# A change to a kernel

A Trainium2 kernel in raw Bass for eight cores. Each change is traced through the code before it is run; then its result is given, and at the end why.

## The inputs

From the reference program:

~~~python
D_MODEL = 1024
BATCH = 1
SEQ = 512
DEPTH = 1
HEAD_DIM = 64
ROPE_THETA = 10000.0
EPS = 1e-6
SWA_Q_HEADS = 8
SWA_KV_HEADS = 2
SWA_WINDOW = 128
SWA_BLOCK = 128
MOBA_HEADS = 8
MOBA_BLOCK = 256
MOBA_TOPK = 3
MOBA_Q_CHUNK = 16
GLA_HEADS = 4
GLA_DK = 64
GLA_DV = 128
GLA_GATE_RANK = 16
GLA_TAU = 16.0
GLA_CHUNK = 64
N_BRANCH = 3
SWA_WIDTH = SWA_Q_HEADS * HEAD_DIM
MOBA_WIDTH = MOBA_HEADS * HEAD_DIM
GLA_WIDTH = GLA_HEADS * GLA_DV
D_FF = -(-8 * D_MODEL // (3 * 256)) * 256
IN_SIZES = (
    SWA_Q_HEADS * HEAD_DIM, SWA_KV_HEADS * HEAD_DIM, SWA_KV_HEADS * HEAD_DIM,
    MOBA_HEADS * HEAD_DIM, MOBA_HEADS * HEAD_DIM, MOBA_HEADS * HEAD_DIM,
    GLA_HEADS * GLA_DK, GLA_HEADS * GLA_DK, GLA_HEADS * GLA_DV,
    GLA_GATE_RANK, GLA_HEADS * GLA_DV,
    N_BRANCH * D_MODEL,
)
D_IN = sum(IN_SIZES)
kernel_name = "hybrid_swa_moba_gla_block"
_drawn_inputs = setup_inputs
def setup_inputs(seed: int = 0) -> dict:
    key = jax.random.key(seed)
    ks = jax.random.split(key, 24)
    f32 = jnp.float32
    nrm = lambda k, shape, scale: jax.random.normal(k, shape, f32) * scale
    gain = lambda k, shape: 1.0 + 0.05 * jax.random.normal(k, shape, f32)
    return {
        "x": nrm(ks[0], (BATCH, SEQ, D_MODEL), 1.0),
        "positions": jnp.broadcast_to(jnp.arange(SEQ, dtype=jnp.int32), (BATCH, SEQ)),
        "attn_norm": gain(ks[1], (DEPTH, D_MODEL)),
        "w_in": nrm(ks[2], (DEPTH, D_MODEL, D_IN), D_MODEL ** -0.5),
        "swa_q_norm": gain(ks[3], (DEPTH, HEAD_DIM)),
        "swa_k_norm": gain(ks[4], (DEPTH, HEAD_DIM)),
        "swa_sinks": nrm(ks[5], (DEPTH, SWA_Q_HEADS), 0.5),
        "moba_q_norm": gain(ks[6], (DEPTH, HEAD_DIM)),
        "moba_k_norm": gain(ks[7], (DEPTH, HEAD_DIM)),
        "gla_w_alpha": nrm(ks[8], (DEPTH, GLA_GATE_RANK, GLA_HEADS * GLA_DK), GLA_GATE_RANK ** -0.5),
        "gla_b_alpha": nrm(ks[9], (DEPTH, GLA_HEADS * GLA_DK), 0.1),
        "gla_out_norm": gain(ks[10], (DEPTH, GLA_DV)),
        "w_branch_swa": nrm(ks[11], (DEPTH, SWA_WIDTH, D_MODEL), SWA_WIDTH ** -0.5),
        "w_branch_moba": nrm(ks[12], (DEPTH, MOBA_WIDTH, D_MODEL), MOBA_WIDTH ** -0.5),
        "w_branch_gla": nrm(ks[13], (DEPTH, GLA_WIDTH, D_MODEL), GLA_WIDTH ** -0.5),
        "w_out": nrm(ks[14], (DEPTH, D_MODEL, D_MODEL), D_MODEL ** -0.5),
        "ffn_norm": gain(ks[15], (DEPTH, D_MODEL)),
        "w_ffn_gate": nrm(ks[16], (DEPTH, D_MODEL, D_FF), D_MODEL ** -0.5),
        "w_ffn_up": nrm(ks[17], (DEPTH, D_MODEL, D_FF), D_MODEL ** -0.5),
        "w_ffn_down": nrm(ks[18], (DEPTH, D_FF, D_MODEL), D_FF ** -0.5),
    }
def setup_inputs(seed=0):
    import zlib
    import numpy as np
    out = dict(_drawn_inputs(seed))
    spreads = {}
    factors = {'swa_q_norm': 8.0,
     'swa_k_norm': 8.0,
     'swa_sinks': 200.0,
     'moba_q_norm': 8.0,
     'moba_k_norm': 8.0,
     'gla_b_alpha': 3.664,
     'gla_out_norm': 2.91}
    for name, (base, spread) in spreads.items():
        noise = np.random.default_rng([zlib.crc32(name.encode()), seed]).standard_normal(out[name].shape)
        drawn = base * np.exp(spread * noise) if base else spread * noise
        out[name] = __import__('jax').numpy.asarray(drawn.astype(out[name].dtype))
    for name, factor in factors.items():
        out[name] = (out[name] * factor).astype(out[name].dtype)
    return out
~~~

## The kernel

This version passes the check below. Parts that the changes do not touch are left out, as marked.

~~~python
from contextlib import ExitStack
import numpy as np
import concourse.bass as bass
from concourse import mybir
F32 = mybir.dt.float32
F32R = mybir.dt.float32r
BF16 = mybir.dt.bfloat16
I32 = mybir.dt.int32
ALU = mybir.AluOpType
ACT = mybir.ActivationFunctionType
AX_X = mybir.AxisListType.X
NCORES = 8
P = 128
D = 1024
S = 512
OWN = S // NCORES
T = S // P
K = D // P
HD = 64
HEADS = 8
KV = 2
PAIRS = HEADS // 2
GH, GDK, GDV = 4, 64, 128
GK = GH * GDK
RANK = 16
F = 2816
FH = F // 2
FK = F // P
WIN = 2 * P
EPS = 1e-6
NEG = -1e30
PAST = S - OWN
C_QA, C_KA, C_VA, C_QB, C_KB, C_VB = 0, 512, 640, 768, 1280, 1792
C_QG, C_KG, C_VG, C_LOW, C_R, C_GATE = 2304, 2560, 2816, 3328, 3344, 3856
KGA_W = GK + RANK
PANELS = [("kga", K, KGA_W, 4, 2), ("kb", K, 512, 4, 2), ("q", K, 1024, 0, 2), ("gate0", K, 1024, 0, 2),
# ... lines 37 to 40 left out
FW = [512, 512, FH - 1024]
# ... lines 42 to 44 left out
CHUNK = 8192
SLOTS = 11
MORE_SLOTS = [("rope", ("gate1", 2)), ("keys_T", ("gate1", 4)), ("linear_values", ("gate2", 4)), ("decays", ("gate2", 4)),
              ("first_rests", ("vb", 0)), ("first_rows", ("vb", 0)), ("last_rests", ("vb", K - 1)),
              ("last_rows", ("vb", K - 1)), ("probabilities", ("br2", 2))]
MORE_SLOT = {}
ALL_SLOTS = SLOTS
# ... lines 52 to 54 left out
CHUNKS = []
AT = {}
STEP = {}
DONE = {}
CHUNK_STEP = []
# ... lines 60 to 76 left out
STREAM = _off
KV_STEPS = [(name, k, w) for name, kt, w, blocks, _ in PANELS if blocks for k in range(kt)]
KV_AT = {(name, k): n for n, (name, k, w) in enumerate(KV_STEPS)}
HI_RING = 4
PLACE = []
AT_ONCE = -1
# ... lines 83 to 90 left out
    _s, _dep = _free.pop(0)
    _uses[_s] += 1
    PLACE.append((_s, _uses[_s], _dep))
XT_AFTER = {0: (1, 2), 1: (3, 4), 2: (5, 6), 3: (7,)}
WARM_UP = 8
COLS = [slice(0, 256), slice(256, 512)]
HALVES_ORDER = [0, 1, 4, 5, 2, 3, 6, 7]
SS_Q = T * HEADS
Q_FG, Q_GQ, Q_GKB, Q_GKA, Q_SINK, Q_GLAG, NQ = 0, 8, 72, 136, 200, 204, 205
def build_layer(nc, x_T, x_own, pos, attn_gain, small_in, w_alpha, key_bias, weights, out):
    ctx = ExitStack()
    with ctx:
        def sem(name):
            return ctx.enter_context(nc.semaphore(name))
        R_RING = 16512
        R_H = R_RING + SLOTS * CHUNK
        R_WHI = R_H + 2 * K * S * 4
        R_ROPE = R_WHI + HI_RING * 2048
        R_LA = R_ROPE + 8192
        R_KB = R_LA + 8192
        R_VG = R_KB + T * 512 * 4
        R_REST = R_VG + T * 512 * 4
        assert K * S * 2 == CHUNK
        def at(name, shape, dt, offset):
            return nc.alloc_sbuf_tensor_at(name, shape, dt, offset=offset)
        R_VB = R_REST
        R_KGA = R_VB + T * 512 * 4
        R_KT = R_KGA + T * GK * 4
# ... lines 119 to 133 left out
        ropa = at("ropa", [P, 2, HEADS, HD], F32, R_ROPE)
        ropb = at("ropb", [P, 2, HEADS, HD], F32, R_ROPE + 4096)
        kmask = at("kmask", [P, S], F32, R_LA)
        la = at("la", [P, T + 2, GK], F32, R_LA)
        sp = at("sp", [P, T, GK], F32, R_LA + 4096)
        ex = at("ex", [P, T, GK], F32, R_LA + 4096)
        ang = at("ang", [P, 3, T + 1, HD // 2], F32, R_LA + 4096)
        turns = at("turns", [P, T + 1, HD // 2], F32, R_LA + 4096 + 1920)
        invf = at("invf", [P, HD // 2], F32, R_LA + 4096 + 2560)
        xT = at("xT", [P, K, S], F32, R_KB)
        kb = at("kb", [P, T, HEADS, HD], F32, R_KB)
        vg = at("vg", [P, T, 512], F32, R_VG)
        off = [R_REST]
        def small(name, shape, dt=F32):
            n = 1
            for v in shape[1:]:
                n *= v
            t = at(name, shape, dt, off[0])
            off[0] += -(-n * (2 if dt == BF16 else 4) // 32) * 32
            return t
# ... lines 154 to 170 left out
        R_KAT = off[0]
        kaT = small("kaT", [P, WIN])
        yaT = at("yaT", [P, PAIRS, OWN], F32, R_KAT)
        R_QT = off[0]
# ... lines 175 to 178 left out
        hO = small("hO", [P, K, OWN])
# ... lines 180 to 184 left out
        R_LOW = off[0]
        alT = small("alT", [P, P])
        low = small("low", [P, T, 32])
        wal = small("wal", [P, GK])
        sr = at("sr", [P, 2 * GDV], F32, R_LOW)
        ycT = at("ycT", [P, GH, OWN], F32, R_LOW + 1024)
        R_CTK = off[0]
        ctk = small("ctk", [P, T, HD])
        stk = small("stk", [P, T, HD])
        tg2 = at("tg2", [P, 512], F32, R_CTK)
        cta = small("cta", [P, 2, HD])
        sta = small("sta", [P, 2, HD])
        ctq = small("ctq", [P, HD])
        stq = small("stq", [P, HD])
        gcol = small("gcol", [P, K])
        posi = small("posi", [P, T + 1], I32)
        posf = small("posf", [P, T + 1])
        sm = small("sm", [P, NQ])
        mask_m = small("mask_m", [P, S], BF16)
        mask_w = small("mask_w", [P, WIN], BF16)
        ident = small("ident", [P, P])
# ... lines 206 to 208 left out
        ones = small("ones", [P, P])
# ... lines 210 to 218 left out
        rr = small("rr", [P, 9])
# ... lines 220 to 225 left out
        qn = qf[:, :].rearrange("p (h d) -> p h d", d=HD)
        PS = ctx.enter_context(nc.psum_tensor("PS", [P, 8, 512], F32))
        w_landed = [sem(f"w_landed{s}") for s in range(ALL_SLOTS)]
        xT_landed = [sem(f"xT_landed{n}") for n in range(K)]
        gain_landed, pos_landed, small_landed = sem("gain_landed"), sem("pos_landed"), sem("small_landed")
        r_ready, r2_ready = sem("r_ready"), sem("r2_ready")
        bias_landed, own_landed = sem("bias_landed"), sem("own_landed")
        out_landed = [sem(f"out_landed{n}") for n in range(2)]
        pe_steps = sem("pe_steps")
        hi_done, lo_done = sem("hi_done"), sem("lo_done")
        act_seq, dve_seq, pool_seq = sem("act_seq"), sem("dve_seq"), sem("pool_seq")
        consts, freqs, ones_set = sem("consts"), sem("freqs"), sem("ones_set")
# ... lines 238 to 265 left out
        BANK = {"q": 0, "gate0": 1, "gate1": 0, "rqg": 4, "gate2": 0, "br0": 4, "br2": 3, "br1": 7, "out": 3,
                "fg0": 4, "fu0": 5, "fg1": 6, "fu1": 7, "fg2": 0, "fu2": 1, "down": 4}
        KV_BANK = {"kga": (0, 1, 2, 3), "kb": (4, 5, 6, 7), "kva": (0, 0), "vg": (6, 7, 1, 5), "vb": (6, 7, 1, 5)}
        PM_BANK = (6, 7, 1, 5)
        PMT_BANK = (3, 0, 2, 4)
        PW_BANK = (2, 3)
        T_BANK = (2, 0)
        BANK2 = {"br1": 5, "out": 6}
        def rows_of(i, h):
            half = h if i < 2 else 1 - h
            return slice(half * OWN, (half + 1) * OWN)
        def slot_of(name, k, c0, c1):
            chunk, first = AT[name, k]
            return ring[PLACE[chunk][0]][:, first + c0:first + c1]
        def lo_of(name, k, w):
            chunk, first = AT[name, k]
            return ring_lo[PLACE[chunk][0]][:, first:first + w]
        def landed(engine, name, k):
            chunk, first = AT[name, k]
            if first == 0:
                s, use, _ = PLACE[chunk]
                engine.wait_ge(w_landed[s], 16 * use)
        @block.sync
        def _(sp_):
            def load_xT(k):
                sp_.dma_start(xT[:, k, :], x_T[k, :, :]).then_inc(xT_landed[k], 16)
            load_xT(0)
            for i, (first, cols) in enumerate(CHUNKS):
                s, use, dep = PLACE[i]
                if dep != AT_ONCE:
                    sp_.wait_ge(pe_steps, CHUNK_STEP[dep])
                if dep == AT["vb", 0][0] and PLACE[i - 1][2] != dep:
                    sp_.dma_start(x_ab[:, :], x_own).then_inc(own_landed, 16)
                src = bass.AP(weights.tensor, first, [[cols, P], [1, cols]])
                sp_.dma_start(ring[s][:, 0:cols], src).then_inc(w_landed[s], 16)
                for k in XT_AFTER.get(i, ()):
                    load_xT(k)
                if i == 5:
                    sp_.dma_start(sm[:, :], small_in).then_inc(small_landed, 16)
                    sp_.dma_start(wal[:, :], w_alpha).then_inc(small_landed, 16)
            for n, c in enumerate(COLS):
                sp_.wait_ge(y_final, n + 1)
                sp_.dma_start(out[:, c], x_ab[:, c]).then_inc(out_landed[n], 16)
            for n in range(2):
                sp_.wait_ge(out_landed[n], 16)
        @block.gpsimd
        def _(pool):
            G = nc.gpsimd
            seq = [0]
            def link(ins):
                seq[0] += 1
                ins.then_inc(pool_seq, 1)
                pool.wait_ge(pool_seq, seq[0])
            def keep(tile, op, base, step, mult, fill):
                n = tile.shape[1]
                return G.affine_select(out=tile, in_=tile, compare_op=op, fill=fill, base=base,
                                       pattern=[[step, n]], channel_multiplier=mult)
            link(G.memset(ident[:, :], 0.0))
            keep(ident[:, :], ALU.not_equal, 0, -1, 1, 1.0).then_inc(consts, 1)
            after, own, past = raw_m[:, 0, :], raw_m[:, 1, :], raw_m[:, 3, :]
            G.memset(raw_m[:, 0:3, :], 1.0)
            G.memset(ctri[:, :], 1.0)
            G.memset(past, 0.0)
            G.memset(am[:, :, :], 0.0)
            link(G.memset(fold[:, :], 0.0))
            keep(after, ALU.is_gt, 0, -1, 1, 0.0)
            keep(own[:, 0:OWN], ALU.is_gt, 0, -1, 1, 0.0)
            keep(own[:, OWN:P], ALU.is_ge, OWN, 1, -1, 0.0)
            for d in (0, OWN, -OWN):
                link(keep(fold[:, :], ALU.not_equal, d, -1, 1, 1.0))
            link(G.memset(past[0:OWN, :], 1.0))
            link(G.memset(own[OWN:P, 0:OWN], 0.0))
            link(G.memset(own[0:OWN, OWN:P], 0.0))
            for h in range(2):
                link(keep(ctri[h * OWN:(h + 1) * OWN, :], ALU.is_ge, 0, 1, -1, 0.0))
            link(G.tensor_copy(identb[:, :], ident[:, :]))
            for n, m in enumerate((after_m, own_m, ones_r, past_m)):
                G.tensor_copy(m[:, :], raw_m[:, n, :])
            G.tensor_copy(cmask[:, :], ctri[:, :]).then_inc(consts, 1)
            pool.wait_ge(consts, 2)
            pool.wait_ge(bias_landed, 16)
            for h in range(2):
                rows = slice(h * OWN, (h + 1) * OWN)
                link(keep(kmask[rows, PAST:S], ALU.is_ge, 0, -1, 1, NEG))
            link(G.tensor_copy(mask_m[:, :], kmask[:, :]))
            for h in range(2):
                rows = slice(h * OWN, (h + 1) * OWN)
                link(keep(kmask[rows, S - WIN:S], ALU.is_gt, S - WIN - PAST + P, 1, -1, NEG))
            G.tensor_copy(mask_w[:, :], kmask[:, S - WIN:S]).then_inc(consts, 1)
        @block.scalar
        def _(act):
            A = nc.scalar.activation
            seq = [0]
            def link(ins):
                seq[0] += 1
                ins.then_inc(act_seq, 1)
                act.wait_ge(act_seq, seq[0])
            act.dma_start(gcol[:, :], attn_gain).then_inc(gain_landed, 16)
            act.dma_start(posi[:, :], pos).then_inc(pos_landed, 16)
            act.dma_start(kmask[:, :], key_bias.to_broadcast([P, S])).then_inc(bias_landed, 16)
            def round_hi(ns):
                for n in ns:
                    name, k, w = KV_STEPS[n]
                    landed(act, name, k)
                    if n >= HI_RING:
                        act.wait_ge(pe_steps, STEP[KV_STEPS[n - HI_RING][:2]])
                    A(whi[n % HI_RING][:, 0:w], slot_of(name, k, 0, w), ACT.Copy).then_inc(hi_done, 1)
            def steps(name):
                return range(KV_AT[name, 0], KV_AT[name, 0] + K)
            act.wait_ge(gain_landed, 16)
            for k in range(K):
                act.wait_ge(xT_landed[k], 16)
                A(hT_h[:, k, :], xT[:, k, :], ACT.Copy, scale=gcol[:, k:k + 1]).then_inc(hT_hi, 1)
                round_hi(steps("kga")[k:k + 1])
            for k in range(K):
                if k % 2 == 0:
                    round_hi(steps("kb")[k // 2:k // 2 + 1])
                sq = sq_a[:, k, :] if k < K // 2 else sq_b[:, k - K // 2, :]
                A(sq, xT[:, k, :], ACT.Square).then_inc(x_squared, 1)
            act.wait_ge(ang_ready, 1)
            A(ang[:, 0:2, :, :], ang[:, 0:2, :, :], ACT.Sin).then_inc(sin_done, 1)
# ... lines 387 to 389 left out
            for t in range(T):
                act.wait_ge(pe_steps, DONE["kb", t])
                A(kb[:, t, :, :], PS[:, KV_BANK["kb"][t], :].rearrange("p (h d) -> p h d", d=HD), ACT.Copy,
                  scale=rr[:, t:t + 1])
                A(kb_sq[:, t, :], PS[:, KV_BANK["kb"][t], :], ACT.Square, scale=rr[:, t:t + 1]).then_inc(kb_out, 1)
            round_hi(steps("kva")[:4])
            act.wait_ge(pe_steps, DONE["q", 0])
            A(qf[:, :], PS[:, 0, :], ACT.Copy, scale=rr[:, 4:5]).then_inc(q_out, 1)
            act.wait_ge(z_read, 1)
            last = A(sp[:, :, :], PS[:, 4:8, 0:GK], ACT.Abs)
            link(last)
            link(A(sp[:, :, :], sp[:, :, :], ACT.Exp, scale=-1.0))
            A(sp[:, :, :], sp[:, :, :], ACT.Ln, bias=1.0).then_inc(soft_done, 1)
            round_hi(steps("kva")[4:])
            act.wait_ge(la_ready, 1)
            A(la_h[:, :, :], la[:, :, :], ACT.Copy).then_inc(la_rounded, 1)
            def gate(b):
                act.wait_ge(pe_steps, DONE[f"gate{b}", 0])
                A(tg[b], PS[:, BANK[f"gate{b}"], :], ACT.Tanh, scale=rr[:, 5:6]).then_inc(gate_out, 1)
            gate(0)
            act.wait_ge(pe_steps, DONE["kva", 1])
            for t in range(2):
                A(kva[:, t, :], PS[:, 0, t * 2 * P:(t + 1) * 2 * P], ACT.Copy,
                  scale=rr[:, T - 2 + t:T - 1 + t]).then_inc(kva_out, 1)
            round_hi(steps("vg")[:4])
            act.wait_ge(pe_steps, DONE["rqg", 0])
            A(sr[:, :], PS[:, 4, 0:2 * GDV], ACT.Tanh, scale=rr[:, 5:6]).then_inc(r_tanh, 1)
            act.wait_ge(sums_done, 1)
            A(qex[0:OWN, :], PS[0:OWN, 5, 0:2 * GDK], ACT.Exp, scale=1 / 16).then_inc(qdecay_out, 1)
# ... lines 419 to 421 left out
            A(ex[0:OWN, 3, :], PS[0:OWN, 3, GK:2 * GK], ACT.Exp, scale=1 / 16)
            A(ex[OWN:P, 3, :], PS[OWN:P, 3, GK:2 * GK], ACT.Exp, scale=-1 / 16).then_inc(decay_done, 1)
            round_hi(steps("vg")[4:])
            for i in range(PAIRS):
                act.wait_ge(kT_T, i + 1)
                A(kT[:, i, :], PS[:, 2 + i % 2, :], ACT.Copy).then_inc(kT_out, 1)
            act.wait_ge(qT_T, 1)
            A(qT[:, :, :], PS[:, 0, :].rearrange("p (i n) -> p i n", i=PAIRS), ACT.Copy).then_inc(qT_out, 1)
            for t in range(T):
                act.wait_ge(pe_steps, DONE["vg", t])
                A(vg[:, t, :], PS[:, KV_BANK["vg"][t], :], ACT.Copy, scale=rr[:, t:t + 1]).then_inc(vg_out, 1)
            act.wait_ge(kdec_ready, 1)
            act.wait_ge(vg_out, T)
            A(vgo[:, :, :], vg[OWN:P, T - 1, :].rearrange("p (i e v) -> p i e v", e=2, v=GDV)[:, :, 0, :],
              ACT.Copy).then_inc(vgo_out, 1)
            round_hi(steps("vb")[:4])
            for n, i in enumerate((0, 2, 1, 3)):
# ... lines 439 to 466 left out
            for i in (0, 2):
                act.wait_ge(pm_T, i + 1)
                A(pmT[:, i, :, :], PS[:, PMT_BANK[i], :].rearrange("p (t n) -> p t n", t=T), ACT.Copy).then_inc(pm_out, 1)
            for t in range(T):
                act.wait_ge(pe_steps, DONE["vb", t])
                A(vb[:, t, :, :], PS[:, KV_BANK["vb"][t], :].rearrange("p (h d) -> p h d", d=HD), ACT.Copy,
                  scale=rr[:, t:t + 1]).then_inc(vb_out, 1)
            for n in range(2):
                act.wait_ge(m_T, n + 1)
                rows = PS[:, T_BANK[n], 0:4 * OWN].rearrange("p (k h n) -> p k h n", h=2, n=OWN)
                for half in range(2):
                    k = 4 * half + 2 * n
                    A(mT[:, k:k + 2, :], rows[:, :, half, :], ACT.Copy, scale=0.5).then_inc(m_out, 1)
            act.wait_ge(x2_ready, 2)
            A(th[:, :], x_ab[:, :], ACT.Square, accum_out=ss[:, 0:1]).then_inc(x2_sq, 1)
            act.wait_ge(r2_ready, 1)
            for g in range(3):
                act.wait_ge(pe_steps, DONE[f"fg{g}", 0])
                if g:
                    act.wait_ge(f_half, g)
                A(th[:, 0:FW[g]], PS[:, BANK[f"fg{g}"], 0:FW[g]], ACT.Tanh, scale=rr[:, 7:8]).then_inc(f_tanh, 1)
        @block.vector
        def _(dve):
            V = nc.vector
            seq = [0]
            def link(ins):
                seq[0] += 1
                ins.then_inc(dve_seq, 1)
                dve.wait_ge(dve_seq, seq[0])
            FACTOR = 64 / 9
            def mean_square(rows, a, n, scale):
                link(V.tensor_scalar(rv[rows, a:n], ss[rows, a:n], FACTOR * scale, FACTOR * EPS, ALU.mult, ALU.add))
            def rsqrt(rows, a, n):
                v, y, u = rv[rows, a:n], ry[rows, a:n], ru[rows, a:n]
                link(V.tensor_scalar(y.bitcast(I32), v.bitcast(I32), 1, None, ALU.logical_shift_right))
                link(V.tensor_scalar(y.bitcast(I32), y.bitcast(I32), -1.0, float(0x5F3759DF), ALU.mult, ALU.add))
                link(V.tensor_tensor(u, y, y, ALU.mult))
                link(V.scalar_tensor_tensor(u, u, -0.5, v, ALU.mult, ALU.mult))
                link(V.scalar_tensor_tensor(y, u, 1.5, y, ALU.add, ALU.mult))
                link(V.tensor_tensor(u, y, y, ALU.mult))
                link(V.tensor_tensor(u, u, v, ALU.mult))
                link(V.scalar_tensor_tensor(u, u, -10 / 3, u, ALU.add, ALU.mult))
                link(V.scalar_tensor_tensor(y, u, 5.0, y, ALU.add, ALU.mult))
            every = slice(0, P)
            half = HD // 2
            V.memset(ones[:, :], 1.0).then_inc(ones_set, 1)
            V.memset(low[:, :, :], 1.0)
            for n in range(half):
                last = V.memset(invf[:, n:n + 1], float(np.float32(10000.0) ** np.float32(-2.0 * n / HD)))
            last.then_inc(freqs, 1)
            def split_lo(ns):
                for n in ns:
                    name, k, w = KV_STEPS[n]
                    dve.wait_ge(hi_done, n + 1)
                    V.tensor_tensor(lo_of(name, k, w), slot_of(name, k, 0, w), whi[n % HI_RING][:, 0:w].bitcast(F32),
                                    ALU.subtract).then_inc(lo_done, 1)
            def steps(name):
                return range(KV_AT[name, 0], KV_AT[name, 0] + K)
            def angles():
                dve.wait_ge(pos_landed, 16)
                dve.wait_ge(freqs, 1)
                link(V.tensor_copy(posf[:, :], posi[:, :]))
                a0 = ang[:, 2, :, :]
                full = [P, T + 1, half]
                link(V.tensor_tensor(a0, posf[:, :].unsqueeze(2).to_broadcast(full),
                                     invf[:, :].unsqueeze(1).to_broadcast(full), ALU.mult))
                magic = 1.5 * 2.0 ** 23
                two_pi = 2.0 * np.pi
                c1 = 6.28125
                c2 = float(np.float32(np.round((two_pi - c1) * 2 ** 22) / 2 ** 22))
                c3 = float(np.float32(two_pi - c1 - c2))
                for n, (turn, shift) in enumerate(((0.25, np.pi / 2), (0.0, 0.0))):
                    r, q = ang[:, n, :, :], turns[:, :, :]
                    link(V.tensor_scalar(q, a0, 1.0 / two_pi, turn, ALU.mult, ALU.add))
                    link(V.tensor_scalar(q, q, magic, None, ALU.add))
                    link(V.tensor_scalar(q, q, magic, None, ALU.subtract))
                    link(V.scalar_tensor_tensor(r, q, -c1, a0, ALU.mult, ALU.add))
                    link(V.scalar_tensor_tensor(r, q, -c2, r, ALU.mult, ALU.add))
                    link(V.scalar_tensor_tensor(r, q, -c3, r, ALU.mult, ALU.add))
                    link(V.tensor_scalar(r, r, float(shift), 3.1415925, ALU.add, ALU.min))
                    last = V.tensor_scalar(r, r, -3.1415925, None, ALU.max)
                    last.then_inc(ang_ready, 1) if n else link(last)
                    split_lo(steps("kb")[2 + n:3 + n])
            def tables():
                dve.wait_ge(small_landed, 32)
                dve.wait_ge(sin_done, 1)
                link(V.tensor_scalar(sm[:, Q_GQ:Q_GQ + HD], sm[:, Q_GQ:Q_GQ + HD], HD ** -0.5, None, ALU.mult))
                V.tensor_scalar(nsink[:, :], sm[:, Q_SINK:Q_SINK + PAIRS], -1.0, None, ALU.mult)
                V.tensor_scalar(sm[:, Q_GLAG:Q_GLAG + 1], sm[:, Q_GLAG:Q_GLAG + 1], 0.5, None, ALU.mult)
                for ct, st_, g, rows in ((ctk[:, :, :], stk[:, :, :], Q_GKB, slice(0, T)),
                                         (cta[:, :, :], sta[:, :, :], Q_GKA, slice(T - 2, T)),
                                         (ctq[:, :].unsqueeze(1), stq[:, :].unsqueeze(1), Q_GQ, slice(T, T + 1))):
                    n = rows.stop - rows.start
                    for h0 in (0, half):
                        gain = sm[:, g + h0:g + h0 + half].unsqueeze(1).to_broadcast([P, n, half])
                        V.tensor_tensor(ct[:, :, h0:h0 + half], ang[:, 0, rows, :], gain, ALU.mult)
                        last = V.tensor_tensor(st_[:, :, h0:h0 + half], ang[:, 1, rows, :], gain, ALU.mult)
                    link(last)
                    last = V.tensor_scalar(st_[:, :, half:HD], st_[:, :, half:HD], -1.0, None, ALU.mult)
                    last.then_inc(tables_done, 1) if g == Q_GQ else link(last)
                dve.wait_ge(tables_done, 1)
            def rope(xs, a, b, ct, st_, n, heads, done, at_=0):
                full = [P, n, heads, HD]
                rs = ry[:, at_:at_ + n * heads].rearrange("p (t h) -> p t h", t=n).unsqueeze(3).to_broadcast(full)
                link(V.tensor_tensor(xs, xs, rs, ALU.mult))
                V.tensor_tensor(a, xs, ct.unsqueeze(2).to_broadcast(full), ALU.mult)
                link(V.tensor_tensor(b, xs, st_.unsqueeze(2).to_broadcast(full), ALU.mult))
                V.tensor_tensor(xs[:, :, :, 0:half], a[:, :, :, 0:half], b[:, :, :, half:HD], ALU.add)
                V.tensor_tensor(xs[:, :, :, half:HD], a[:, :, :, half:HD], b[:, :, :, 0:half],
                                ALU.add).then_inc(done, 1)
            dve.wait_ge(gain_landed, 16)
            for k in range(K):
                dve.wait_ge(hT_hi, k + 1)
                V.scalar_tensor_tensor(hT_l[:, k, :], xT[:, k, :], gcol[:, k:k + 1], hT_h[:, k, :].bitcast(F32),
                                       ALU.mult, ALU.subtract).then_inc(hT_lo, 1)
                split_lo(steps("kga")[k:k + 1])
            V.tensor_tensor(hO[:, :, :], xT[:, :, PAST:S], gcol[:, :].unsqueeze(2).to_broadcast([P, K, OWN]),
                            ALU.mult).then_inc(hO_ready, 1)
            split_lo(steps("kb")[0:2])
            angles()
# ... lines 587 to 596 left out
            V.tensor_scalar(rr[:, 5:6], ry[:, T:T + 1], 0.5, None, ALU.mult)
            V.tensor_scalar(rr[:, 6:7], ry[:, T:T + 1], GDK ** -0.5, None, ALU.mult).then_inc(r_ready, 1)
            dve.wait_ge(r_ready, 1)
            for t in range(T):
                dve.wait_ge(pe_steps, DONE["kga", t])
                V.tensor_scalar(kga[:, t, :], PS[:, t, 0:GK], rr[:, t:t + 1], None, ALU.mult).then_inc(kga_out, 1)
            V.tensor_tensor(low[:, :, 32 - RANK:], PS[:, 0:T, GK:KGA_W],
                            rr[:, 0:T].unsqueeze(2).to_broadcast([P, T, RANK]), ALU.mult).then_inc(kga_out, 1)
            tables()
            dve.wait_ge(low_T, 1)
# ... lines 607 to 612 left out
            dve.wait_ge(z_done, 1)
            V.tensor_scalar(la[:, 0:T, :], PS[:, 4:8, 0:GK], 0.0, None, ALU.min).then_inc(z_read, 1)
            dve.wait_ge(q_out, 1)
            link(V.tensor_tensor(ropa[:, 0, :, :], qn, qn, ALU.mult))
# ... lines 617 to 628 left out
            def rope_keys(n):
                t0 = 2 * n
                rope(kb[:, t0:t0 + 2, :, :], ropa[:, :, :, :], ropb[:, :, :, :], ctk[:, t0:t0 + 2, :],
                     stk[:, t0:t0 + 2, :], 2, HEADS, kb_roped, HEADS * t0)
                dve.wait_ge(kb_roped, n + 1)
# ... lines 634 to 708 left out
            def half_whole(name, n):
                if n == 0:
                    dve.wait_ge(half_done[name], 1)
                    return PS[:, BANK[name], 0:256]
                dve.wait_ge(pe_steps, DONE[name, 0])
                return PS[:, BANK2[name], 0:256]
# ... lines 715 to 753 left out
        def _(pe):
# ... lines 755 to 763 left out
                    def product(j, part):
                        rows = slice(blocks[j] * P, (blocks[j] + 1) * P)
                        c0 = j * w if shared else 0
                        weights_ = lo_of(name, k, w) if part == 2 else whi[n % HI_RING][:, 0:w]
                        return mm(PS[:, KV_BANK[name][j], c0:c0 + w], (hT_l if part == 1 else hT_h)[:, k, rows], weights_,
                                  start=k == 0 and part == 0 and not (shared and j), stop=k == K - 1 and part == 2,
                                  skip_group_check=shared)
                    def wait_for(part):
                        if part == 0:
                            pe.wait_ge(hi_done, n + 1)
                            if rows_hi:
                                pe.wait_ge(rows_hi, k + 1)
                        if part == 1 and rows_lo:
                            pe.wait_ge(rows_lo, k + 1)
                        if part == 2:
                            pe.wait_ge(lo_done, n + 1)
# ... lines 780 to 797 left out
            def pair_panel(name, rowsT, free=None, kt=K, ready=None, ks=None):
                w = next(p[2] for p in PANELS if p[0] == name)
                a = w // 2
                for k in ks or range(kt):
                    landed(pe, name, k)
                    if k == 0 and free:
                        free()
                    if ready:
                        ready(k)
                    lhs = rowsT[:, k, :]
                    mm(PS[0:OWN, BANK[name], 0:a], lhs, slot_of(name, k, 0, a), start=k == 0, stop=k == kt - 1)
                    mm(PS[OWN:P, BANK[name], 0:a], lhs, slot_of(name, k, a, w), start=k == 0,
                       stop=k == kt - 1).then_inc(pe_steps, 1)
            def half_panel(name, rowsT, n, ks, kt=K, ready=None):
                for k in ks:
# ... lines 813 to 821 left out
                    elif k == kt - 1:
                        last.then_inc(half_done[name], 1)
            pe.wait_ge(ones_set, 1)
            for _ in range(WARM_UP):
                mm(PS[:, 7, 0:P], ones[:, :], ones[:, :], start=True, stop=True)
            kv_panel("kga", range(T), rows_hi=hT_hi, rows_lo=hT_lo)
            def sums_of_squares(k):
                if k != 5:
                    return
                pe.wait_ge(sq_added, 1)
                for t in range(T):
                    mm(PS[:, 0, KGA_W + t:KGA_W + t + 1], sq_a[:, 0, t * P:(t + 1) * P], ones[:, 0:1], start=True,
                       stop=True)
                for h in range(2):
                    last = mm(PS[h * OWN:(h + 1) * OWN, 0, KGA_W + T:KGA_W + T + 1], sq_a[:, 0, PAST:S], ones[:, 0:1],
                              start=True, stop=True)
                last.then_inc(x_sums, 1)
# ... lines 839 to 842 left out
            pe.wait_ge(hO_ready, 1)
            pair_panel("q", hO)
            pe.wait_ge(low_out, 1)
            pe.wait_ge(small_landed, 32)
            pe.wait_ge(kb_out, T)
            for t in range(T):
                r = slice(32 * t, 32 * t + 32)
# ... lines 850 to 852 left out
            kv_panel("kva", (T - 2, T - 1), lambda j: pe.wait_ge(q_out, 1))
            pair_panel("rqg", hO, free=lambda: pe.wait_ge(soft_done, 1))
            pe.wait_ge(la_split, 1)
            for t, terms in enumerate([[(after_m, 0), (ones_r, T + 1)], [(after_m, 1), (ones_r, T)],
# ... lines 857 to 863 left out
            def keys_T(pairs):
                pe.wait_ge(kb_roped, 2)
                for i in pairs:
                    if i < 2:
                        pe.wait_ge(decay_done, 1)
                    else:
                        pe.wait_ge(kT_out, i - 1)
                    for t in range(T):
                        last = tr(PS[:, 2 + i % 2, t * P:(t + 1) * P], kb[:, t, 2 * i:2 * i + 2, :]
                                  .rearrange("p h d -> p (h d)"), ident[:, :])
                    last.then_inc(kT_T, 1)
            def queries_T():
                pe.wait_ge(q_roped, 1)
                pe.wait_ge(kva_out, 2)
                for i in range(PAIRS):
                    last = tr(PS[:, 0, i * P:(i + 1) * P], qf[:, i * P:(i + 1) * P], ident[:, :])
                last.then_inc(qT_T, 1)
            def beside_linear_values(k):
                if k == 4:
                    keys_T((0, 1))
                if k == 5:
                    keys_T((2, 3))
                if k == 6:
                    queries_T()
            def linear_values_free(j):
                if j == 2:
                    pe.wait_ge(gate_out, 1)
                if j == 3:
                    pe.wait_ge(qdecay_out, 1)
            kv_panel("vg", range(T), linear_values_free, beside_linear_values)
            pair_panel("gate1", hO, free=lambda: pe.wait_ge(qT_out, 1), ks=range(0, 2))
            pe.wait_ge(r_read, 1)
            pe.wait_ge(ka_roped, 1)
# ... lines 897 to 918 left out
            def window(i):
                return PS[:, PW_BANK[i // 2], (i % 2) * WIN:(i % 2 + 1) * WIN]
# ... lines 921 to 973 left out
            def probabilities_T(i):
                pe.wait_ge(m_probs, i + 1)
                for t in range(T):
                    last = tr(PS[:, PMT_BANK[i], t * P:(t + 1) * P], pm[:, i, t * P:(t + 1) * P], ident[:, :])
                last.then_inc(pm_T, 1)
# ... lines 979 to 1009 left out
            def rows_T(src, bank, n, c0=0, first=0):
                for j in range(first, n):
                    last = tr(PS[:, bank, j * P:(j + 1) * P], src[:, c0 + j * P:c0 + (j + 1) * P], ident[:, :])
                return last
            def merged_T(n):
                pe.wait_ge(merged, n + 1)
                rows_T(mrg, T_BANK[n], 2, 256 * n).then_inc(m_T, 1)
            def second_T(n):
                pe.wait_ge(x2_ready, n + 1)
                rows_T(x_ab, T_BANK[n], 2, 256 * n).then_inc(h2_T, 1)
# ... lines 1020 to 1035 left out
            def hidden_T(g):
                pe.wait_ge(f_ready, g + 1)
                if g == 2:
                    pe.wait_ge(f_out, 1)
                rows_T(act_f, 2 + g % 2, FW[g] // P, 512 * g).then_inc(f_T, 1)
            def second_ready(k):
                if k == 0:
                    pe.wait_ge(h2_out, 2)
                if k == 1:
                    second_T(1)
                if k == 4:
                    pe.wait_ge(h2_out, 4)
            pair_panel("fg0", hO_halves, ready=second_ready)
            pe.wait_ge(x2_sq, 1)
            mm(PS[:, 1, 0:1], fold[:, :], ss[:, 0:1], start=True, stop=True).then_inc(x2_sum, 1)
            pair_panel("fu0", hO_halves)
            pair_panel("fg1", hO_halves)
# ... lines 1053 to 1057 left out
            def hidden_ready(k):
                if k == 0:
                    pe.wait_ge(f_out, 1)
                if k == 8:
                    hidden_T(2)
                    pe.wait_ge(f_out, 2)
                if k == 16:
                    pe.wait_ge(f_out, 3)
            pair_panel("down", OrderedRows(aT, DOWN_ORDER), kt=FK, ready=hidden_ready)
class OrderedRows:
    def __init__(self, tile, order):
        self.tile, self.order = tile, order
    def __getitem__(self, key):
        return self.tile[key[0], self.order[key[1]], key[2]]
DOWN_ORDER = [h * 11 + j for g in (range(0, 4), range(4, 8), range(8, 11)) for h in range(2) for j in g]
def head_order(w):
    return w.reshape(-1, 2, PAIRS, HD).transpose(0, 2, 1, 3).reshape(-1, HEADS * HD)
# ... lines 1075 to 1103 left out
def build_program():
    nc = bass.Bass("TRN2", target_bir_lowering=False)
    def arg(name, shape, dt=F32, kind="ExternalInput"):
        return nc.dram_tensor(name, shape, dt, kind=kind).ap()
    build_layer(nc, arg("in_x_T", [K, P, S]), arg("in_x_own", [P, 512]),
                arg("in_pos", [P, T + 1], I32), arg("in_attn_gain", [P, K]), arg("in_small", [P, NQ]),
                arg("in_w_alpha", [P, GK]),
                arg("in_key_bias", [1, S]), arg("in_weights", [STREAM]), arg("out", [P, 512], kind="ExternalOutput"))
    return nc
def kernel(x, positions, attn_norm, w_in, swa_q_norm, swa_k_norm, swa_sinks, moba_q_norm, moba_k_norm,
           gla_w_alpha, gla_b_alpha, gla_out_norm, w_branch_swa, w_branch_moba, w_branch_gla, w_out,
           ffn_norm, w_ffn_gate, w_ffn_up, w_ffn_down):
    from concourse.bass_utils import run_bass_kernel_spmd
    a = lambda v: np.ascontiguousarray(np.asarray(v))
    rows = lambda v, n: np.repeat(a(v).reshape(1, -1), n, 0)
    x, positions = a(x)[0], a(positions)[0]
    weights = stream(a(w_in)[0], [a(w_branch_swa)[0], a(w_branch_moba)[0], a(w_branch_gla)[0]], a(w_out)[0],
                     a(w_ffn_gate)[0], a(w_ffn_up)[0], a(w_ffn_down)[0])
    halves = lambda v: np.repeat(a(v).reshape(2, -1), OWN, 0)
    sinks = halves(swa_sinks)
    sinks[:, 2:] = sinks[::-1, 2:]
    packed = np.concatenate([
        a(ffn_norm).reshape(K, P).T, np.concatenate([rows(swa_q_norm, OWN), rows(moba_q_norm, OWN)], 0),
        rows(moba_k_norm, P), rows(swa_k_norm, P), sinks, a(gla_out_norm).reshape(P, 1)], 1)
    w_alpha = np.zeros((T, 32, GK), np.float32)
    w_alpha[:, 0] = a(gla_b_alpha)[0]
    w_alpha[:, 32 - RANK:] = a(gla_w_alpha)[0]
    w_alpha = w_alpha.reshape(P, GK)
    x_padded = np.concatenate([np.zeros((PAST, D), x.dtype), x], 0)
    pos_padded = np.concatenate([np.zeros((PAST,), positions.dtype), positions], 0)
    maps = []
    for c in range(NCORES):
        own = slice(c * OWN, (c + 1) * OWN)
        seen = slice(c * OWN, c * OWN + S)
        pos = np.concatenate([pos_padded[seen].reshape(T, P), np.tile(positions[own], 2).reshape(1, P)], 0)
        bias = np.zeros((1, S), np.float32)
        bias[0, 0:PAST - c * OWN] = NEG
        maps.append({
            "in_x_T": a(x_padded[seen].T.reshape(K, P, S)),
            "in_x_own": a(x[own].reshape(OWN, 2, 512).transpose(1, 0, 2).reshape(P, 512)),
            "in_pos": a(pos.T), "in_attn_gain": a(a(attn_norm).reshape(K, P).T), "in_small": packed,
            "in_w_alpha": w_alpha, "in_key_bias": bias, "in_weights": weights})
    res = run_bass_kernel_spmd(build_program(), maps, core_ids=list(range(NCORES)))
    out = np.empty((1, S, D), np.float32)
    for c in range(NCORES):
        out[0, c * OWN:(c + 1) * OWN] = res.results[c]["out"].reshape(2, OWN, 512).transpose(1, 0, 2).reshape(OWN, D)
    return out
~~~

## The check

Each version is built for the chip and then run in the instruction-level simulator with its race detector on. The run must end, and the outputs must be finite and agree with the reference within bounds. A version can fail by a data race, a semaphore race, a deadlock, NaN or inf, wrong values, a read of memory that it has not written, or a refusal by the build. The simulator fills memory that was never written with NaN and refuses most reads of bytes that still belong to an earlier tile.

## Change 1, to the kernel above

~~~diff
--- before.py
+++ after.py
@@ -91,13 +91,15 @@
     _s, _dep = _free.pop(0)
     _uses[_s] += 1
     PLACE.append((_s, _uses[_s], _dep))
-XT_AFTER = {0: (1, 2), 1: (3, 4), 2: (5, 6), 3: (7,)}
-WARM_UP = 8
+HEAD = 16
+X_PIECES = [(0, 1), (1, 3), (3, 5), (5, 8)]
+X_PIECE = {k: n for n, (a, b) in enumerate(X_PIECES) for k in range(a, b)}
+WARM_UP = 10
 COLS = [slice(0, 256), slice(256, 512)]
 HALVES_ORDER = [0, 1, 4, 5, 2, 3, 6, 7]
 SS_Q = T * HEADS
-Q_FG, Q_GQ, Q_GKB, Q_GKA, Q_SINK, Q_GLAG, NQ = 0, 8, 72, 136, 200, 204, 205
-def build_layer(nc, x_T, x_own, pos, attn_gain, small_in, w_alpha, key_bias, weights, out):
+Q_FG, Q_GQ, Q_GKB, Q_GKA, Q_SINK, Q_GLAG, NS = 0, 8, 72, 136, 200, 204, 208
+def build_layer(nc, x_head, x_T, x_own, small_in, weights, out):
     ctx = ExitStack()
     with ctx:
         def sem(name):
@@ -134,6 +136,7 @@
         ropa = at("ropa", [P, 2, HEADS, HD], F32, R_ROPE)
         ropb = at("ropb", [P, 2, HEADS, HD], F32, R_ROPE + 4096)
         kmask = at("kmask", [P, S], F32, R_LA)
+        column = at("column", [P, S], F32, R_LA + 2048)
         la = at("la", [P, T + 2, GK], F32, R_LA)
         sp = at("sp", [P, T, GK], F32, R_LA + 4096)
         ex = at("ex", [P, T, GK], F32, R_LA + 4096)
@@ -141,6 +144,10 @@
         turns = at("turns", [P, T + 1, HD // 2], F32, R_LA + 4096 + 1920)
         invf = at("invf", [P, HD // 2], F32, R_LA + 4096 + 2560)
         xT = at("xT", [P, K, S], F32, R_KB)
+        head = at("head", [P, HEAD + S], F32, R_KB - HEAD * 4)
+        gcol = at("gcol", [P, K], F32, R_KB - HEAD * 4)
+        posi = at("posi", [P, HEAD - K], I32, R_KB - HEAD * 4 + 4 * K)
+        unseen = head[:, K + T + 1:K + T + 2]
         kb = at("kb", [P, T, HEADS, HD], F32, R_KB)
         vg = at("vg", [P, T, 512], F32, R_VG)
         off = [R_REST]
@@ -185,7 +192,6 @@
         R_LOW = off[0]
         alT = small("alT", [P, P])
         low = small("low", [P, T, 32])
-        wal = small("wal", [P, GK])
         sr = at("sr", [P, 2 * GDV], F32, R_LOW)
         ycT = at("ycT", [P, GH, OWN], F32, R_LOW + 1024)
         R_CTK = off[0]
@@ -196,10 +202,10 @@
         sta = small("sta", [P, 2, HD])
         ctq = small("ctq", [P, HD])
         stq = small("stq", [P, HD])
-        gcol = small("gcol", [P, K])
-        posi = small("posi", [P, T + 1], I32)
         posf = small("posf", [P, T + 1])
-        sm = small("sm", [P, NQ])
+        smalls = at("smalls", [P, NS + GK], F32, off[0])
+        sm = small("sm", [P, NS])
+        wal = small("wal", [P, GK])
         mask_m = small("mask_m", [P, S], BF16)
         mask_w = small("mask_w", [P, WIN], BF16)
         ident = small("ident", [P, P])
@@ -226,10 +232,10 @@
         qn = qf[:, :].rearrange("p (h d) -> p h d", d=HD)
         PS = ctx.enter_context(nc.psum_tensor("PS", [P, 8, 512], F32))
         w_landed = [sem(f"w_landed{s}") for s in range(ALL_SLOTS)]
-        xT_landed = [sem(f"xT_landed{n}") for n in range(K)]
-        gain_landed, pos_landed, small_landed = sem("gain_landed"), sem("pos_landed"), sem("small_landed")
+        xT_landed = [sem(f"xT_landed{n}") for n in range(len(X_PIECES))]
+        small_landed = sem("small_landed")
         r_ready, r2_ready = sem("r_ready"), sem("r2_ready")
-        bias_landed, own_landed = sem("bias_landed"), sem("own_landed")
+        own_landed = sem("own_landed")
         out_landed = [sem(f"out_landed{n}") for n in range(2)]
         pe_steps = sem("pe_steps")
         hi_done, lo_done = sem("hi_done"), sem("lo_done")
@@ -287,8 +293,13 @@
                 engine.wait_ge(w_landed[s], 16 * use)
         @block.sync
         def _(sp_):
-            def load_xT(k):
-                sp_.dma_start(xT[:, k, :], x_T[k, :, :]).then_inc(xT_landed[k], 16)
+            def load_xT(n):
+                k0, k1 = X_PIECES[n]
+                if n == 0:
+                    sp_.dma_start(head[:, :], x_head).then_inc(xT_landed[n], 16)
+                else:
+                    src = bass.AP(x_T.tensor, (k0 - 1) * P * S, [[(k1 - k0) * S, P], [1, (k1 - k0) * S]])
+                    sp_.dma_start(xT[:, k0:k1, :].rearrange("p k s -> p (k s)"), src).then_inc(xT_landed[n], 16)
             load_xT(0)
             for i, (first, cols) in enumerate(CHUNKS):
                 s, use, dep = PLACE[i]
@@ -298,11 +309,10 @@
                     sp_.dma_start(x_ab[:, :], x_own).then_inc(own_landed, 16)
                 src = bass.AP(weights.tensor, first, [[cols, P], [1, cols]])
                 sp_.dma_start(ring[s][:, 0:cols], src).then_inc(w_landed[s], 16)
-                for k in XT_AFTER.get(i, ()):
-                    load_xT(k)
-                if i == 5:
-                    sp_.dma_start(sm[:, :], small_in).then_inc(small_landed, 16)
-                    sp_.dma_start(wal[:, :], w_alpha).then_inc(small_landed, 16)
+                if i + 1 < len(X_PIECES):
+                    load_xT(i + 1)
+                if i == 4:
+                    sp_.dma_start(smalls[:, :], small_in).then_inc(small_landed, 16)
             for n, c in enumerate(COLS):
                 sp_.wait_ge(y_final, n + 1)
                 sp_.dma_start(out[:, c], x_ab[:, c]).then_inc(out_landed[n], 16)
@@ -321,6 +331,7 @@
                 return G.affine_select(out=tile, in_=tile, compare_op=op, fill=fill, base=base,
                                        pattern=[[step, n]], channel_multiplier=mult)
             link(G.memset(ident[:, :], 0.0))
+            G.iota(column[:, :], pattern=[[1, S]], base=0, channel_multiplier=0, allow_small_or_imprecise_dtypes=True)
             keep(ident[:, :], ALU.not_equal, 0, -1, 1, 1.0).then_inc(consts, 1)
             after, own, past = raw_m[:, 0, :], raw_m[:, 1, :], raw_m[:, 3, :]
             G.memset(raw_m[:, 0:3, :], 1.0)
@@ -343,7 +354,8 @@
                 G.tensor_copy(m[:, :], raw_m[:, n, :])
             G.tensor_copy(cmask[:, :], ctri[:, :]).then_inc(consts, 1)
             pool.wait_ge(consts, 2)
-            pool.wait_ge(bias_landed, 16)
+            pool.wait_ge(xT_landed[0], 16)
+            link(G.tensor_scalar(kmask[:, :], column[:, :], unseen, NEG, ALU.is_lt, ALU.mult))
             for h in range(2):
                 rows = slice(h * OWN, (h + 1) * OWN)
                 link(keep(kmask[rows, PAST:S], ALU.is_ge, 0, -1, 1, NEG))
@@ -360,9 +372,6 @@
                 seq[0] += 1
                 ins.then_inc(act_seq, 1)
                 act.wait_ge(act_seq, seq[0])
-            act.dma_start(gcol[:, :], attn_gain).then_inc(gain_landed, 16)
-            act.dma_start(posi[:, :], pos).then_inc(pos_landed, 16)
-            act.dma_start(kmask[:, :], key_bias.to_broadcast([P, S])).then_inc(bias_landed, 16)
             def round_hi(ns):
                 for n in ns:
                     name, k, w = KV_STEPS[n]
@@ -372,9 +381,10 @@
                     A(whi[n % HI_RING][:, 0:w], slot_of(name, k, 0, w), ACT.Copy).then_inc(hi_done, 1)
             def steps(name):
                 return range(KV_AT[name, 0], KV_AT[name, 0] + K)
-            act.wait_ge(gain_landed, 16)
+            act.wait_ge(ones_set, 1)
+            A(rr[:, 7:8], ones[:, 0:1], ACT.Copy)
             for k in range(K):
-                act.wait_ge(xT_landed[k], 16)
+                act.wait_ge(xT_landed[X_PIECE[k]], 16)
                 A(hT_h[:, k, :], xT[:, k, :], ACT.Copy, scale=gcol[:, k:k + 1]).then_inc(hT_hi, 1)
                 round_hi(steps("kga")[k:k + 1])
             for k in range(K):
@@ -523,9 +533,9 @@
             def steps(name):
                 return range(KV_AT[name, 0], KV_AT[name, 0] + K)
             def angles():
-                dve.wait_ge(pos_landed, 16)
+                dve.wait_ge(xT_landed[0], 16)
                 dve.wait_ge(freqs, 1)
-                link(V.tensor_copy(posf[:, :], posi[:, :]))
+                link(V.tensor_copy(posf[:, :], posi[:, 0:T + 1]))
                 a0 = ang[:, 2, :, :]
                 full = [P, T + 1, half]
                 link(V.tensor_tensor(a0, posf[:, :].unsqueeze(2).to_broadcast(full),
@@ -548,7 +558,7 @@
                     last.then_inc(ang_ready, 1) if n else link(last)
                     split_lo(steps("kb")[2 + n:3 + n])
             def tables():
-                dve.wait_ge(small_landed, 32)
+                dve.wait_ge(small_landed, 16)
                 dve.wait_ge(sin_done, 1)
                 link(V.tensor_scalar(sm[:, Q_GQ:Q_GQ + HD], sm[:, Q_GQ:Q_GQ + HD], HD ** -0.5, None, ALU.mult))
                 V.tensor_scalar(nsink[:, :], sm[:, Q_SINK:Q_SINK + PAIRS], -1.0, None, ALU.mult)
@@ -574,7 +584,6 @@
                 V.tensor_tensor(xs[:, :, :, 0:half], a[:, :, :, 0:half], b[:, :, :, half:HD], ALU.add)
                 V.tensor_tensor(xs[:, :, :, half:HD], a[:, :, :, half:HD], b[:, :, :, 0:half],
                                 ALU.add).then_inc(done, 1)
-            dve.wait_ge(gain_landed, 16)
             for k in range(K):
                 dve.wait_ge(hT_hi, k + 1)
                 V.scalar_tensor_tensor(hT_l[:, k, :], xT[:, k, :], gcol[:, k:k + 1], hT_h[:, k, :].bitcast(F32),
@@ -843,7 +852,7 @@
             pe.wait_ge(hO_ready, 1)
             pair_panel("q", hO)
             pe.wait_ge(low_out, 1)
-            pe.wait_ge(small_landed, 32)
+            pe.wait_ge(small_landed, 16)
             pe.wait_ge(kb_out, T)
             for t in range(T):
                 r = slice(32 * t, 32 * t + 32)
@@ -1105,10 +1114,8 @@
     nc = bass.Bass("TRN2", target_bir_lowering=False)
     def arg(name, shape, dt=F32, kind="ExternalInput"):
         return nc.dram_tensor(name, shape, dt, kind=kind).ap()
-    build_layer(nc, arg("in_x_T", [K, P, S]), arg("in_x_own", [P, 512]),
-                arg("in_pos", [P, T + 1], I32), arg("in_attn_gain", [P, K]), arg("in_small", [P, NQ]),
-                arg("in_w_alpha", [P, GK]),
-                arg("in_key_bias", [1, S]), arg("in_weights", [STREAM]), arg("out", [P, 512], kind="ExternalOutput"))
+    build_layer(nc, arg("in_x_head", [P, HEAD + S]), arg("in_x_T", [(K - 1) * P * S]), arg("in_x_own", [P, 512]),
+                arg("in_small", [P, NS + GK]), arg("in_weights", [STREAM]), arg("out", [P, 512], kind="ExternalOutput"))
     return nc
 def kernel(x, positions, attn_norm, w_in, swa_q_norm, swa_k_norm, swa_sinks, moba_q_norm, moba_k_norm,
            gla_w_alpha, gla_b_alpha, gla_out_norm, w_branch_swa, w_branch_moba, w_branch_gla, w_out,
@@ -1124,7 +1131,8 @@
     sinks[:, 2:] = sinks[::-1, 2:]
     packed = np.concatenate([
         a(ffn_norm).reshape(K, P).T, np.concatenate([rows(swa_q_norm, OWN), rows(moba_q_norm, OWN)], 0),
-        rows(moba_k_norm, P), rows(swa_k_norm, P), sinks, a(gla_out_norm).reshape(P, 1)], 1)
+        rows(moba_k_norm, P), rows(swa_k_norm, P), sinks, a(gla_out_norm).reshape(P, 1),
+        np.zeros((P, 3), np.float32)], 1)
     w_alpha = np.zeros((T, 32, GK), np.float32)
     w_alpha[:, 0] = a(gla_b_alpha)[0]
     w_alpha[:, 32 - RANK:] = a(gla_w_alpha)[0]
@@ -1136,13 +1144,14 @@
         own = slice(c * OWN, (c + 1) * OWN)
         seen = slice(c * OWN, c * OWN + S)
         pos = np.concatenate([pos_padded[seen].reshape(T, P), np.tile(positions[own], 2).reshape(1, P)], 0)
-        bias = np.zeros((1, S), np.float32)
-        bias[0, 0:PAST - c * OWN] = NEG
+        x_T = x_padded[seen].T.reshape(K, P, S)
+        head = np.concatenate([a(attn_norm).reshape(K, P).T, a(pos.T).astype(np.int32).view(np.float32),
+                               np.full((P, HEAD - K - T - 1), PAST - c * OWN, np.float32), x_T[0]], 1)
+        pieces = [x_T[k0:k1].transpose(1, 0, 2).reshape(-1) for k0, k1 in X_PIECES[1:]]
         maps.append({
-            "in_x_T": a(x_padded[seen].T.reshape(K, P, S)),
+            "in_x_head": a(head), "in_x_T": np.concatenate(pieces),
             "in_x_own": a(x[own].reshape(OWN, 2, 512).transpose(1, 0, 2).reshape(P, 512)),
-            "in_pos": a(pos.T), "in_attn_gain": a(a(attn_norm).reshape(K, P).T), "in_small": packed,
-            "in_w_alpha": w_alpha, "in_key_bias": bias, "in_weights": weights})
+            "in_small": np.concatenate([packed, w_alpha], 1), "in_weights": weights})
     res = run_bass_kernel_spmd(build_program(), maps, core_ids=list(range(NCORES)))
     out = np.empty((1, S, D), np.float32)
     for c in range(NCORES):
~~~

### Trace

1. Hunks in order.
- Constants: `XT_AFTER` goes; `HEAD = 16`, `X_PIECES` and `X_PIECE` come; `WARM_UP` 8 to 10; `NQ` 205 becomes `NS` 208.
- New tiles: `column` at `R_LA + 2048`; `head`, `gcol` at `R_KB - 64`, `posi` at `R_KB - 32`; `unseen` is `head` column 13.
- `wal` leaves the place after `low`; `gcol` and `posi` leave the small area; `smalls` overlays `sm` and `wal`.
- Semaphores: `xT_landed` is 4 long; `gain_landed`, `pos_landed`, `bias_landed` are removed.
- Sync queue: x in 4 pieces, one `smalls` load at chunk 4.
- Pool: `iota` into `column`, and a `tensor_scalar` makes `kmask`.
- Scalar: three DMAs removed, a copy into `rr[:, 7:8]` added, waits re-indexed.
- Vector and PE: `small_landed` 16; the `gain_landed` wait removed; `posi[:, 0:T + 1]`.
- Host: inputs packed to match.

2. Do the x pieces land where they are read? Piece 0 is `head`, 16 + 512 = 528 columns, 2112 bytes from `R_KB - 64`, so columns 16 to 527 are `xT[:, 0, :]`. Pieces 1 to 3 have offsets 0, 2·P·S and 4·P·S, with rows of 1024, 1024 and 1536 elements. The host concatenates `x_T[k0:k1].transpose(1, 0, 2)` in the same order, 7·P·S in all, which is the declared size. `X_PIECE` gives 0; 1, 1; 2, 2; 3, 3, 3, and each semaphore receives one 16. Loads follow chunks 0, 1 and 2. The layout agrees for k = 0, 3 and 7.

3. Who orders the head fields? `gcol` is columns 0 to 7, `posi` 8 to 15 (five positions used), `unseen` 13. The host gives 8 + 5 + 3 = 16. Scalar waits `xT_landed[0]` before its first `gcol` read. Vector waits `hT_hi`, raised after that Scalar read. Pool and `angles` wait `xT_landed[0]` directly. Integers travel as raw bits between fp32 tensors and are read through an I32 tile. No field lacks a writer.

4. Does the 64-byte head prefix meet another tile? `sp` and `ex` span `R_LA + 4096` to `R_LA + 8192`, which is `R_KB`, so their last 64 bytes hold these fields. `ang`, `turns` and `invf` end at 4096 + 2688 and miss them. The first `sp` write follows `act.wait_ge(z_read, 1)`, raised by Vector after its `hO`, `hT_l` and `angles` reads. Pool's `unseen` read precedes `consts` 3. The `la` write already had to follow Pool's use of `kmask` in the same bytes; its wait is not among the printed lines. This placement shows no fault of its own.

5. Is the mask the same? `column < unseen` gives 1 or 0, times NEG: columns below `PAST - c*OWN` become NEG and the rest a zero. On core 7 that bound is 448 - 448 = 0, so none are masked; on core 0 it is 448. The old `bias[0, 0:PAST - c * OWN]` agrees. `column` and `unseen` are SBUF, legal for Pool. The `iota` precedes several linked Pool instructions and the `consts` wait. A per-partition scalar stays on its own core's partitions. `column` takes 2048 bytes to `R_LA + 4096`, ahead of `ang`. The values close.

6. Does the packed small load fit? 8 + 64·3 + 4 + 1 = 205, plus 3 zeros = 208, which is 832 bytes and a multiple of 32. So `wal` starts exactly at `smalls` column 208; 208 + 256 = 464 matches the DMA. One DMA gives 16, and both printed waits ask 16. The new Scalar copy into `rr[:, 7:8]` waits `ones_set`, and later `hT_hi` increments on Scalar precede Vector's work on `rr`. Nothing breaks here.

7. What depended on `wal` standing after `low`? Before the change, `R_LOW` held `alT` (128·4 = 512), `low` (4·32·4 = 512) and `wal` (256·4 = 1024), 2048 bytes in all. Two overlays rely on it: `sr` at `R_LOW`, 2·128·4 = 1024 bytes, and `ycT = at("ycT", [P, GH, OWN], F32, R_LOW + 1024)`, 4·64·4 = 1024 bytes. So `ycT` used exactly the bytes of `wal`, and `R_CTK = off[0]` came at `R_LOW + 2048`.

8. After the change only `alT` and `low` advance `off`, so `R_CTK` is `R_LOW + 1024`. The address of `ycT` is unchanged: it now starts at `R_CTK`. There `ctk` has 4·64·4 = 1024 bytes and `tg2 = at("tg2", [P, 512], F32, R_CTK)` has 2048 bytes. Every byte of `ycT` is also `ctk` and the first half of `tg2`. No printed line between `R_LOW` and `R_CTK` closes the gap.

9. Are these lives disjoint? `ctk` is read by `rope_keys` for the roped keys, which precede the `kT` copies, so its end may come before `ycT` is written. `tg2` is different. By name and shape it is the third gate's tanh, written by Scalar's `gate` helper after `DONE["gate2", 0]` and needed when the linear branch's product is merged. `ycT` is the transposed linear-attention output, needed as rows of the linear branch's product `br2`. The product needs all of `ycT` before it ends, and the merge needs `tg2` after it. Can the tanh come after the product? Gate 2 sits in bank 0. `PMT_BANK` is (3, 0, 2, 4), so a probability transpose reuses bank 0, and the `MORE_SLOTS` entry `("probabilities", ("br2", 2))` frees the probabilities by step 2 of `br2`. Thus bank 0 must have been emptied into `tg2` before `br2` reads its last `ycT` slice. The lives overlap.

10. What orders the two writes? The helper shows only a wait on `pe_steps` before the Scalar write of `tg[b]`; it names no semaphore of `ycT`. The code that writes `ycT` and calls `gate(2)` is left out. The old layout kept the two apart, so no wait between them was needed for these bytes. Per the Trainium skill's overview, engines run in parallel and synchronise only by semaphores, so if the two writes are on separate engines they are unordered unless another chain happens to link them. If such a chain exists, one tensor still overwrites the other.

11. Weighing: the input repacking and mask hold. Moving `wal` makes `ycT` share 1024 bytes per partition with live `tg2`, a fault on every schedule. The forecast is an unordered access pair reported by the race detector.

Verdict before the run: it fails with a data race (chance of passing: 5 in 100).

### Result

The version read memory that it had not written, or went out of bounds.

~~~text
RuntimeError: Attempt to read data for sbuf tensor xT_106 (id: 69) accessed memory that's potentially conflicting with
  - head_107 (line 117, 
~~~

## Trying a fix

The message refuses a read of `xT` (id 69) because its bytes potentially conflict with `head`; "line 117" belongs to the `head` entry, where the text is cut. Change 1 makes the first load write `head[:, :]`, 16 + 512 columns from `R_KB - 64`, while Scalar reads those bytes as `xT[:, 0, :]`. The wait on `xT_landed[0]` orders the read, but the bytes belong to another tensor. `gcol` and `posi` repeat the slip, and `smalls` does with `sm` and `wal`. Each packed load needs one tensor, with slices as its fields; that keeps the single DMA. Steps 2, 3 and 6 checked addresses and waits only. Steps 7 to 9 found a further fault, `ycT` on `tg2`: packing `wal` first and placing `smalls` after `low` restores the old overlay without more space.

~~~diff
--- before.py
+++ after.py
@@ -144,8 +144,8 @@
         turns = at("turns", [P, T + 1, HD // 2], F32, R_LA + 4096 + 1920)
         invf = at("invf", [P, HD // 2], F32, R_LA + 4096 + 2560)
-        xT = at("xT", [P, K, S], F32, R_KB)
-        head = at("head", [P, HEAD + S], F32, R_KB - HEAD * 4)
-        gcol = at("gcol", [P, K], F32, R_KB - HEAD * 4)
-        posi = at("posi", [P, HEAD - K], I32, R_KB - HEAD * 4 + 4 * K)
+        head = at("head", [P, HEAD + K * S], F32, R_KB - HEAD * 4)
+        xT = head[:, HEAD:HEAD + K * S].rearrange("p (k s) -> p k s", s=S)
+        gcol = head[:, 0:K]
+        posi = head[:, K:HEAD].bitcast(I32)
         unseen = head[:, K + T + 1:K + T + 2]
         kb = at("kb", [P, T, HEADS, HD], F32, R_KB)
@@ -193,4 +193,7 @@
         alT = small("alT", [P, P])
         low = small("low", [P, T, 32])
+        smalls = small("smalls", [P, GK + NS])
+        wal = smalls[:, 0:GK]
+        sm = smalls[:, GK:GK + NS]
         sr = at("sr", [P, 2 * GDV], F32, R_LOW)
         ycT = at("ycT", [P, GH, OWN], F32, R_LOW + 1024)
@@ -204,7 +207,4 @@
         stq = small("stq", [P, HD])
         posf = small("posf", [P, T + 1])
-        smalls = at("smalls", [P, NS + GK], F32, off[0])
-        sm = small("sm", [P, NS])
-        wal = small("wal", [P, GK])
         mask_m = small("mask_m", [P, S], BF16)
         mask_w = small("mask_w", [P, WIN], BF16)
@@ -297,8 +297,8 @@
                 k0, k1 = X_PIECES[n]
                 if n == 0:
-                    sp_.dma_start(head[:, :], x_head).then_inc(xT_landed[n], 16)
+                    sp_.dma_start(head[:, 0:HEAD + S], x_head).then_inc(xT_landed[n], 16)
                 else:
                     src = bass.AP(x_T.tensor, (k0 - 1) * P * S, [[(k1 - k0) * S, P], [1, (k1 - k0) * S]])
-                    sp_.dma_start(xT[:, k0:k1, :].rearrange("p k s -> p (k s)"), src).then_inc(xT_landed[n], 16)
+                    sp_.dma_start(head[:, HEAD + k0 * S:HEAD + k1 * S], src).then_inc(xT_landed[n], 16)
             load_xT(0)
             for i, (first, cols) in enumerate(CHUNKS):
@@ -1152,5 +1152,5 @@
             "in_x_head": a(head), "in_x_T": np.concatenate(pieces),
             "in_x_own": a(x[own].reshape(OWN, 2, 512).transpose(1, 0, 2).reshape(P, 512)),
-            "in_small": np.concatenate([packed, w_alpha], 1), "in_weights": weights})
+            "in_small": np.concatenate([w_alpha, packed], 1), "in_weights": weights})
     res = run_bass_kernel_spmd(build_program(), maps, core_ids=list(range(NCORES)))
     out = np.empty((1, S, D), np.float32)
~~~

All fields of a packed load are now read through the tensor that the DMA writes. `smalls` takes 464 columns, 1856 bytes, the same total as the failing version, and `ycT` again covers exactly the 1024 bytes of `wal`, ahead of `R_CTK`. The risks are a left-out line that needs `xT`, `sm` or `wal` as a tensor instead of a slice, later reads of `sm` once `ycT` owns the other part of `smalls`, and an ordering fault on `column`. A pass is more likely than not. Chance of passing: 77 in 100.

The patched version passed the check.

The pass bears out that this checker wants the loaded bytes read through the tensor that the load writes; the patched version was not run on a chip. For the x and head bytes only the naming changed. "`ycT` on `tg2`" as a fault rests on left-out lines: the overlap is printed, the meeting lives are not. The reordered `smalls` removes it, but no run tested that hunk, or the `smalls` views, alone. The packed loads are kept.

## Why change 1 failed

The rule comes from the message and from the check's refusal of most reads of bytes that still belong to an earlier tile: for most reads, bytes last written through one tensor may not be read through another overlapping tensor, even where a semaphore orders the two. Before the change each of these loads wrote the tensor that its readers named, as in `sp_.dma_start(xT[:, k, :], ...)`. On a chip the head load delivers the right bytes and the wait covers all 16 increments, so to that read only the checker objects; not run.

The trace in hindsight. Step 2 closed with "The layout agrees", testing addresses and never the name under which the bytes were written. Step 3's "No field lacks a writer" has the same gap: `gcol` and `posi` are read through tensors that no line writes. Step 4 asked which tiles the head prefix meets and passed over `gcol` and `posi`, so its "no fault of its own" does not stand. Step 6 did it again with `smalls` against `sm` and `wal`, and step 11 built on these steps when it said that the input repacking holds. The printed `at(...)` declarations, beside a DMA to `head` and a read of `xT`, showed the mismatch.

Steps 7 and 8 recounted correctly: `ycT` did come to lie on `ctk` and half of `tg2`. The patched version does not have this overlap, since `smalls` now follows `low` with `wal` first, under `ycT`. Whether the overlap would have failed is not run. Step 9 inferred overlapping lives from bank and slot tables, and step 11's "a fault on every schedule" went beyond that. Even if real, it needs the late branch stage, while the first x read comes at the kernel's start, so the ranking was also wrong.

To carry over. When a change packs several inputs into one load through a wider tensor laid over existing ones, check that each read of the loaded bytes, until they are written again, uses the tensor the load wrote, or a view of it; equal addresses and a correct wait do not satisfy this checker.
